# A change to a kernel

A Trainium2 kernel in Tile. Each change is traced through the code before it is run; then its result is given, and at the end why.

## The inputs

From the reference program:

~~~python
D_MODEL = 1024
BATCH = 1
SEQ = 1024
DEPTH = 1
DEC_BATCH = 8
DEC_SEQ = 4
PAST_LEN = 8192
PAGE_SIZE = 128
D_MIX = D_MODEL
D_CONV = D_MIX // 2
CONV_HEADS = 8
D_POOL = D_MIX - D_CONV
POOL_WINDOWS = (2, 4, 8, 16)
N_POOL_GROUPS = len(POOL_WINDOWS)
POOL_GC = D_POOL // N_POOL_GROUPS
POOL_MAX = max(POOL_WINDOWS)
CONV_W = 3
D_IN = 4 * D_CONV + 2 * D_POOL
EPS = 1e-6
kernel_name = "hymba_conv_pool_decoder_step"
_drawn_inputs = setup_inputs
def setup_inputs(seed: int = 0) -> dict:
    key = jax.random.key(seed)
    ks = jax.random.split(key, 12)
    f32 = jnp.float32
    x_prompt = jax.random.normal(ks[0], (BATCH, SEQ, D_MODEL), f32)
    x_sample = jax.random.normal(ks[1], (DEC_BATCH, DEC_SEQ, D_MODEL), f32)
    state_conv = jax.random.normal(ks[2], (DEPTH, DEC_BATCH, CONV_W - 1, D_CONV), f32)
    state_pool = jax.random.normal(ks[3], (DEPTH, DEC_BATCH, POOL_MAX - 1, D_POOL), f32)
    norm_g = 1.0 + 0.02 * jax.random.normal(ks[4], (DEPTH, D_MODEL), f32)
    w_in = jax.random.normal(ks[5], (DEPTH, D_MODEL, D_IN), f32) * D_MODEL ** -0.5
    conv_w = jax.random.normal(ks[6], (DEPTH, CONV_W, D_CONV), f32) * CONV_W ** -0.5
    pool_w = jax.random.normal(ks[7], (DEPTH, N_POOL_GROUPS, POOL_GC, POOL_GC), f32) * POOL_GC ** -0.5
    pool_scale = 1.0 + 0.02 * jax.random.normal(ks[8], (DEPTH, D_POOL), f32)
    w_out = jax.random.normal(ks[9], (DEPTH, D_MIX, D_MODEL), f32) * D_MIX ** -0.5
    final_g = 1.0 + 0.02 * jax.random.normal(ks[10], (D_MODEL,), f32)
    return {"x_prompt": x_prompt, "x_sample": x_sample,
            "state_conv": state_conv, "state_pool": state_pool,
            "norm_g": norm_g, "w_in": w_in, "conv_w": conv_w, "pool_w": pool_w,
            "pool_scale": pool_scale, "w_out": w_out, "final_g": final_g}
def setup_inputs(seed=0):
    import zlib
    import numpy as np
    out = dict(_drawn_inputs(seed))
    spreads = {}
    factors = {}
    for name, (base, spread) in spreads.items():
        noise = np.random.default_rng([zlib.crc32(name.encode()), seed]).standard_normal(out[name].shape)
        drawn = base * np.exp(spread * noise) if base else spread * noise
        out[name] = __import__('jax').numpy.asarray(drawn.astype(out[name].dtype))
    for name, factor in factors.items():
        out[name] = (out[name] * factor).astype(out[name].dtype)
    return out
~~~

## The kernel

This version passes the check below.

~~~python
from contextlib import ExitStack
import concourse.bass as bass
import concourse.tile as tile
from concourse import mybir
from concourse._compat import with_exitstack
F32 = mybir.dt.float32
F32R = mybir.dt.float32r
AF = mybir.ActivationFunctionType
ALU = mybir.AluOpType
ET = mybir.EngineType
P = 128
D = 1024
KD = D // P
KH = KD // 2
SEQ = 1024
NB, NS = 8, 4
NSAMP = NB * NS
TOK = SEQ + NSAMP
NT = 3
TN = TOK // NT
NG = 4
NJ = 4
TAPS = 3
PM = 16
NWARM = 10
EPS = 1e-6
PAIRS = [(("za", 0), ("b", 0)), (("c", 0), ("u", 0)), (("v", 0), ("zb", 0)),
         (("c", 1), ("u", 1)), (("v", 1), ("zb", 1)), (("za", 1), ("b", 1)),
         (("c", 2), ("u", 2)), (("v", 3), ("zb", 3)), (("za", 2), ("b", 2)),
         (("v", 2), ("zb", 2)), (("c", 3), ("u", 3)), (("za", 3), ("b", 3))]
NP = len(PAIRS)
M_ORDER = [t for pair in PAIRS for t in pair]
NF = 2
M_BASE = {"b": 0, "c": 512, "u": 1024, "za": 1536, "v": 2048, "zb": 2560}
E_ORDER = [0, 4, 1, 5, 2, 7, 6, 3]
WF = NF * P + 1
NTT = 5
T0 = NTT * P
TC = TOK - T0
NTOK = (TOK + P - 1) // P
C_CW = 0
C_PS = C_CW + TAPS * NJ
C_CNT = C_PS + NG
C_FG = C_CNT + PM
C_ALL = C_FG + KD
@with_exitstack
def trunk(ctx, tc, xt, xres, xct, w_first, w_in, w_out, pool_w, par, fg, sconv, spool,
          yt, yc_out, nconv_p, npool_p, nconv_s, npool_s):
    nc = tc.nc
    cst = ctx.enter_context(tc.tile_pool(name="cst", bufs=1))
    xp = ctx.enter_context(tc.tile_pool(name="xp", bufs=1))
    wp = ctx.enter_context(tc.tile_pool(name="wp", bufs=1))
    tp = ctx.enter_context(tc.tile_pool(name="tp", bufs=9))
    sp = ctx.enter_context(tc.tile_pool(name="sp", bufs=3))
    sm = ctx.enter_context(tc.tile_pool(name="sm", bufs=2))
    ps = ctx.enter_context(tc.tile_pool(name="ps", bufs=8, space=bass.MemoryType.PSUM))
    cols = [slice(n * TN, (n + 1) * TN) for n in range(NT)]
    both = slice(0, 2 * TN)
    MUL, ADD, SUB = ALU.mult, ALU.add, ALU.subtract
    n0, n1, n2 = cols
    vt = nc.vector.tensor_tensor
    def tmp(name, dtype=F32):
        return tp.tile([P, TOK], dtype, tag="tmp", name=name)
    def snap(name):
        return sp.tile([P, TN], F32, tag="snap", name=name)
    def bank(name):
        return ps.tile([P, 512], F32, tag="ps", name=name)
    def xtile(tag, name):
        return xp.tile([P, 2, KH, TN], F32R, tag=tag, name=name)
    wz = nc.const_aps.tensor(1.0, [P, 512], mybir.dt.bfloat16)
    pw = bank("warm")
    for _ in range(NWARM):
        nc.tensor.matmul(pw, wz[:, 0:P], wz, start=True, stop=True)
    raw = {2: xp.tile([P, KD, TN], F32, tag="xa", name="raw_2"),
           1: xp.tile([P, KD, TN], F32, tag="xc", name="raw_1"),
           0: xp.tile([P, KD, TN], F32, tag="xd", name="raw_0")}
    wfraw = wp.tile([P, KD, WF], F32, tag="wraw", name="wfraw")
    def load_x(n, k, m):
        nc.sync.dma_start(raw[n][:, k:k + m, :], xt[:, n * KD + k:n * KD + k + m, :])
    for k, m in ((0, 1), (1, 1), (2, 1), (3, 2), (5, 3)):
        nc.sync.dma_start(wfraw[:, k:k + m, :], w_first[:, k:k + m, :])
        for n in (2, 0):
            load_x(n, k, m)
    for k in (0, 4):
        load_x(1, k, 4)
    wraw = {}
    def load_w(p):
        t = wp.tile([P, 4, KH * P], F32, tag="tw", name=f"wraw_{p}")
        nc.sync.dma_start(t, w_in[:, 2 * p - 2:2 * p].rearrange("p t (h k) c -> p (t h) (k c)", h=2))
        wraw[p] = t
    load_w(1)
    eps = cst.tile([P, 1], F32, name="eps")
    nc.vector.memset(eps, EPS)
    warm = cst.tile([P, 1], F32, name="warm")
    nc.scalar.activation(warm[:, 0:1], eps, AF.Sqrt)
    ones = tmp("ones")[:, :P]
    nc.vector.memset(ones, 1.0)
    one = cst.tile([P, 1], F32, name="one")
    nc.vector.memset(one, 1.0)
    onesr = cst.tile([P, P], F32R, name="onesr")
    nc.vector.tensor_copy(onesr, ones)
    ident = sm.tile([P, 19 * NB], F32, tag="swin", name="ident")[:, :P]
    nc.gpsimd.memset(ident, 0.0)
    nc.gpsimd.affine_select(out=ident, in_=ident, compare_op=ALU.not_equal, fill=1.0, base=0,
                            pattern=[[-1, P]], channel_multiplier=1)
    ss = cst.tile([P, NTOK], F32, name="ss")
    nc.vector.memset(ss, 1.0)
    part = cst.tile([P, C_ALL], F32, name="part")
    scb = cst.tile([P, NJ, 6 * NB], F32, name="scb")
    spb = cst.tile([P, NG, 19 * NB], F32, name="spb")
    vb = cst.tile([P, PM + TOK], F32, name="vb")
    nc.vector.memset(vb[:, 0:PM], 0.0)
    up = cst.tile([P, 2 + TOK], F32, name="up")
    nc.vector.memset(up[:, 0:2], 0.0)
    ncp = cst.tile([P, NJ, 2], F32, name="ncp")
    npp = cst.tile([P, NG, PM - 1], F32, name="npp")
    R = cst.tile([P, TOK], F32, name="R")
    R2 = cst.tile([P, TOK], F32, name="R2")
    gain = cst.tile([P, KD], F32, name="gain")
    def split2(hi, lo, src):
        nc.scalar.activation(hi, src, AF.Copy)
        nc.vector.tensor_tensor(lo, src, hi.bitcast(F32), op=ALU.subtract)
    def split(dst, src):
        split2(dst[:, 0], dst[:, 1], src)
    A11, A12, A22 = xtile("xe", "A11"), xtile("xf", "A12"), xtile("xg", "A22")
    A21 = xtile("xb", "A21")
    pl = [xtile("xh", "pl_0"), xtile("xi", "pl_1")]
    blocks = {(0, 0): A11, (0, 1): A12, (1, 0): A21, (1, 1): A22, (2, 0): pl[0], (2, 1): pl[1]}
    def split_x(n, k, m):
        dst = blocks[n, k // KH]
        ks = slice(k % KH, k % KH + m)
        split2(dst[:, 0, ks], dst[:, 1, ks], raw[n][:, k:k + m])
    def wtile(i, shape, name, dtype=F32R):
        return wp.tile(shape, dtype, tag=f"wt{i}", name=name)
    w0 = [wtile(h, [P, 2, KH, 2 * P], f"w0_{h}") for h in range(2)]
    def prep_w0(k):
        t, q = w0[k // KH], k % KH
        src, g = wfraw[:, k, :2 * P], wfraw[:, k, 2 * P:]
        nc.scalar.activation(t[:, 0, q], src, AF.Copy, scale=g)
        nc.vector.scalar_tensor_tensor(t[:, 1, q], src, g, t[:, 0, q].bitcast(F32),
                                       op0=ALU.mult, op1=ALU.subtract)
    pm = {}
    def project_first(n, k):
        if k == 0:
            for i in range(2):
                pm[i, n] = bank(f"pm_{i}_{n}")[:, :TN]
        for s, (a, b) in enumerate(((0, 0), (1, 0), (0, 1))):
            for i in range(2):
                nc.tensor.matmul(pm[i, n], w0[k // KH][:, a, k % KH, i * P:(i + 1) * P],
                                 blocks[n, k // KH][:, b, k % KH],
                                 start=k == 0 and s == 0, stop=k == KD - 1 and s == 2)
    unit = {}
    tw = {}
    def gain_w(p, ks=range(KD)):
        for k in ks:
            t = wraw[p][:, 0::2] if k < KH else wraw[p][:, 1::2]
            t = t[:, :, k % KH * P:(k % KH + 1) * P]
            nc.scalar.activation(t, t, AF.Copy, scale=gain[:, k:k + 1])
    def make_t(p, steps=(0, 1)):
        w = wraw[p]
        if 0 in steps:
            tw[p] = wp.tile([P, 4, KH * P], F32, tag="wraw", name=f"tw_{p}")
        t = tw[p]
        if 0 in steps:
            vt(t[:, 0:2], w[:, 2:4], w[:, 0::2], op=SUB)
        if 1 in steps:
            vt(t[:, 2], w[:, 3], t[:, 0], op=SUB)
            vt(t[:, 3], w[:, 1], t[:, 2], op=SUB)
    slot = {}
    def make_unit(p, u):
        if p not in slot:
            q = slot[p - 1]
            slot[p] = {"a": q["spare"], "d": q["a"], "c": q["c"], "b": q["d"], "spare": q["b"]}
        t = wtile(slot[p][u], [P, 2, 2, KH * P], f"w{u}_{p}")
        src = {"a": wraw, "b": wraw, "c": tw, "d": tw}[u][p][:, 0:2 if u in "ac" else 4][:, -2:]
        split(t, src)
        unit[p, u] = t
    WHERE = {"B21": ("a", 1), "B11": ("a", 0), "B12": ("b", 0), "B22": ("b", 1),
             "T1": ("c", 0), "T3": ("c", 1), "T2": ("d", 0), "T4": ("d", 1)}
    def block(pt, p, w, x, first, last):
        u, i = WHERE[w]
        t = unit[p, u]
        seq = [(k, a, b) for k in range(KH) for a, b in ((0, 1), (1, 0))]
        seq += [(k, 0, 0) for k in range(KH)]
        for s, (k, a, b) in enumerate(seq):
            nc.tensor.matmul(pt, t[:, a, i, k * P:(k + 1) * P], x[:, b, k],
                             start=first and s == 0, stop=last and s == len(seq) - 1,
                             skip_group_check=True)
    def load_rows(t, xk):
        nc.sync.dma_start(xk, xres[t * P:(t + 1) * P])
        return xk
    def square_rows(t, xk):
        nc.scalar.activation(xk, xk, AF.Square, accum_out=ss[:, t:t + 1])
    REST = 2 * TN - T0
    def squares_head(acc):
        sh = vb[:, PM:PM + KD * REST].rearrange("p (k c) -> p k c", k=KD)
        nc.scalar.activation(sh, raw[1][:, :, TN - REST:], AF.Square)
        return sh
    def sums_head(acc, sh):
        vt(sh[:, :4], sh[:, :4], sh[:, 4:], op=ADD)
        vt(sh[:, :2], sh[:, :2], sh[:, 2:4], op=ADD)
        vt(acc[:, :REST], sh[:, 0], sh[:, 1], op=ADD)
    def squares_last():
        sq = []
        for k in range(0, KD, 3):
            t = tmp(f"sq_{k}").rearrange("p (k c) -> p k c", c=TN)[:, :min(3, KD - k)]
            nc.scalar.activation(t, raw[2][:, k:min(k + 3, KD)], AF.Square)
            sq.append(t)
        return sq
    def sums_last(acc, sq):
        out = acc[:, REST:TC]
        vt(sq[0], sq[0], sq[1], op=ADD)
        vt(sq[0][:, :2], sq[0][:, :2], sq[2], op=ADD)
        yield
        vt(out, sq[0][:, 0], sq[0][:, 1], op=ADD)
        vt(out, out, sq[0][:, 2], op=ADD)
    def sums_rest(acc):
        pt = bank("rest")
        for t in range(NTT, NTOK):
            m = min(P, TOK - t * P)
            i = t - NTT
            nc.tensor.matmul(pt[:m, i:i + 1], acc[:, i * P:i * P + m], one, start=True, stop=True)
        nc.scalar.copy(ss[:, NTT:NTOK - 1], pt[:, :NTOK - 1 - NTT])
        nc.scalar.copy(ss[:NSAMP, NTOK - 1:], pt[:NSAMP, NTOK - 1 - NTT:NTOK - NTT])
    def rows():
        mru = sm.tile([P, 3, NTOK], F32, tag="mru", bufs=1, name="mru")
        ms, r, u = mru[:, 0], mru[:, 1], mru[:, 2]
        nc.vector.tensor_scalar(ms, ss, 1.0 / D, EPS, op0=ALU.mult, op1=ALU.add)
        nc.scalar.activation(u, ms, AF.Sqrt)
        nc.vector.reciprocal(r, u)
        nc.vector.tensor_tensor(u, ms, r, op=ALU.mult)
        nc.vector.tensor_tensor(u, u, r, op=ALU.mult)
        nc.vector.tensor_scalar(u, u, -0.5, 1.5, op0=ALU.mult, op1=ALU.add)
        nc.vector.tensor_tensor(r, r, u, op=ALU.mult)
        rh = sm.tile([P, NTOK], F32R, tag="rh", bufs=1, name="rh")
        nc.scalar.activation(rh, r, AF.Copy)
        vt(u, r, rh.bitcast(F32), op=ALU.subtract)
        dh, dl = (tp.tile([P, TOK], F32R, tag="tmp", name=f"diag_{a}") for a in range(2))
        for t in range(NTOK):
            m = min(P, TOK - t * P)
            nc.scalar.activation(dh[:, t * P:t * P + m], ident[:, :m], AF.Copy, scale=rh[:, t:t + 1].bitcast(F32))
            nc.vector.tensor_scalar(dl[:, t * P:t * P + m], ident[:, :m], u[:, t:t + 1], None, op0=ALU.mult)
        return dh, dl
    def rows_out(diag):
        for n in range(NT):
            pt = bank(f"pr_{n}")[:, :TN]
            for a in (1, 0):
                nc.tensor.matmul(pt, onesr, diag[a][:, cols[n]], start=a == 1, stop=a == 0)
            nc.scalar.copy(R[:, cols[n]], pt)
        nc.scalar.activation(R2, R, AF.Square)
    def sums_row(sums, name):
        w = sums.shape[1]
        pt = bank(f"pr_{name}")[:, :w]
        two = [tp.tile([P, TOK], F32R, tag="tmp", name=f"two_{a}_{name}")[:, :w] for a in range(2)]
        split2(two[0], two[1], sums)
        for a in (1, 0):
            nc.tensor.matmul(pt, onesr, two[a], start=a == 1, stop=a == 0)
        return pt
    def rows_rsqrt(out, pt, name):
        t = tp.tile([P, 512], F32, tag="tmp", name=f"rt_{name}")[:, :pt.shape[1]]
        nc.scalar.activation(t, pt, AF.Sqrt, scale=1.0 / D, bias=eps[:, 0:1])
        nc.vector.reciprocal(out, t)
        nc.vector.scalar_tensor_tensor(t, pt, D * EPS, out, op0=ALU.add, op1=ALU.mult)
        nc.vector.tensor_tensor(t, t, out, op=ALU.mult)
        nc.vector.tensor_scalar(t, t, -0.5 / D, 1.5, op0=ALU.mult, op1=ALU.add)
        nc.vector.tensor_tensor(out, out, t, op=ALU.mult)
    def silu(z):
        nc.scalar.activation(z, z, AF.Silu)
    done = []
    spill = []
    def finish_mix(m, name):
        done.append(m)
        if len(done) < KD:
            d = tc.dram_tile([P, TOK], F32, name=f"spill_{name}")
            nc.sync.dma_start(d, m)
            spill.append(d)
    pooled = {}
    szb = {}
    pws = cst.tile([P, 2, NG, P], F32R, name="pws")
    def after_v(g):
        w = 2 << g
        nc.scalar.copy(spb[:, g, 15 * NB:], vb[:, PM + SEQ:])
        nc.scalar.copy(npp[:, g, :], vb[:, PM + SEQ - 15:PM + SEQ])
        a, sa = vb, spb[:, g, :]
        bufs = [tmp(f"win_{g}_{z}") for z in range(min(g + 1, 2))]
        sbufs = [sm.tile([P, 19 * NB], F32, tag="swin", name=f"swin_{g}_{z}") for z in range(min(g + 1, 2))]
        st = 0
        for l in range(g + 1):
            s = 1 << l
            lo2 = 2 * s
            o, so = bufs[l % 2], sbufs[l % 2]
            nc.vector.tensor_tensor(o[:, lo2:PM + SEQ], a[:, lo2:PM + SEQ], a[:, lo2 - s:PM + SEQ - s], op=ALU.add)
            st += s
            nc.vector.tensor_tensor(so[:, st * NB:], sa[:, st * NB:], sa[:, (st - s) * NB:(19 - s) * NB], op=ALU.add)
            a, sa = o, so
        pt = tmp(f"pl_{g}")
        nc.vector.scalar_tensor_tensor(pt[:, 0:SEQ], a[:, PM:PM + SEQ], 1.0 / w, vb[:, PM:PM + SEQ],
                                       op0=ALU.mult, op1=ALU.subtract)
        nc.vector.scalar_tensor_tensor(pt[:, SEQ:], sa[:, 15 * NB:], 1.0 / w, spb[:, g, 15 * NB:],
                                       op0=ALU.mult, op1=ALU.subtract)
        e = w - 1
        ft = sm.tile([P, PM], F32, tag="first", bufs=1, name=f"first_{g}")
        nc.vector.tensor_tensor(ft[:, :e], a[:, PM:PM + e], part[:, C_CNT:C_CNT + e], op=ALU.mult)
        nc.vector.tensor_tensor(pt[:, 0:e], ft[:, :e], vb[:, PM:PM + e], op=ALU.subtract)
        two = [tmp(f"pooled_{g}_{a}", F32R) for a in range(2)]
        split2(two[0], two[1], pt)
        pooled[g] = two
    def pool_linear(g):
        m = tmp(f"yb_{g}")
        for n in range(NT):
            pt = bank(f"pp_{g}_{n}")
            for s, (a, b) in enumerate(((0, 1), (1, 0), (0, 0))):
                nc.tensor.matmul(pt[:, :TN], pws[:, a, g, :], pooled[g][b][:, cols[n]],
                                 start=(s == 0), stop=(s == 2))
            nc.vector.scalar_tensor_tensor(m[:, cols[n]], pt[:, :TN], part[:, C_PS + g:C_PS + g + 1],
                                           szb[g][:, cols[n]], op0=ALU.mult, op1=ALU.mult)
        finish_mix(m, f"b_{g}")
    keep = {}
    def after_u(j):
        nc.scalar.copy(scb[:, j, 2 * NB:], up[:, 2 + SEQ:])
        nc.scalar.copy(ncp[:, j, :], up[:, SEQ:SEQ + 2])
        yc = tmp(f"yc_{j}")
        cw = [part[:, C_CW + 4 * t + j:C_CW + 4 * t + j + 1] for t in range(TAPS)]
        nc.scalar.activation(yc[:, :SEQ], up[:, 0:SEQ], AF.Copy, scale=cw[0])
        nc.scalar.activation(yc[:, SEQ:], scb[:, j, 0:NSAMP], AF.Copy, scale=cw[0])
        for t in (1, 2):
            nc.vector.scalar_tensor_tensor(yc[:, :SEQ], up[:, t:t + SEQ], cw[t], yc[:, :SEQ],
                                           op0=ALU.mult, op1=ALU.add)
            nc.vector.scalar_tensor_tensor(yc[:, SEQ:], scb[:, j, t * NB:t * NB + NSAMP], cw[t],
                                           yc[:, SEQ:], op0=ALU.mult, op1=ALU.add)
        vt(yc, yc, R, op=MUL)
        keep["yc"] = yc
    begun = {}
    def first_a(p):
        a = bank(f"a_{p}")[:, :TN]
        s1 = snap(f"s1_{p}")
        block(a, p, "B11", A11, True, False)
        nc.scalar.copy(s1, a)
        begun[p] = a, s1
    def strassen(p, S1, S2, S3, S4, hooks):
        (q, j), (_, _) = PAIRS[p]
        if q == "v":
            left = vb[:, PM:]
            right = szb[j] = tmp(f"szb_{j}")
            scale = R
        elif q == "c":
            left, right = tmp(f"t_{j}"), tmp(f"um_{j}")
            scale = R2
        else:
            left, right = tmp(f"z_{j}"), tmp(f"y_{j}")
            scale = R
        def plain(i, name):
            pt = bank(name)[:, :TN]
            block(pt, p, ("B11", "B12")[i], pl[0], True, False)
            block(pt, p, ("B21", "B22")[i], pl[1], False, True)
            return pt
        if p not in begun:
            first_a(p)
        a, s1 = begun[p]
        b = bank(f"b_{p}")[:, :TN]
        block(b, p, "T2", S2, True, False)
        t1 = snap(f"t1_{p}")
        vt(t1, b, s1, op=ADD)
        c = bank(f"c_{p}")[:, :TN]
        block(c, p, "T1", S1, True, False)
        pL = plain(0, f"l_{p}")
        hooks.get("rest", lambda: None)()
        late = "rows" in hooks
        if not late:
            vt(left[:, n2], pL, scale[:, n2], op=MUL)
        block(a, p, "B21", A12, False, True)
        if not late:
            vt(left[:, n0], a, scale[:, n0], op=MUL)
        block(b, p, "T3", S3, False, False)
        t2 = snap(f"t2_{p}")
        vt(t2, b, s1, op=ADD)
        vt(right[:, n1], c, t2, op=ADD)
        hooks["early"]()
        hooks.get("rows", lambda: None)()
        pR = plain(1, f"r_{p}")
        if late:
            vt(left[:, n2], pL, scale[:, n2], op=MUL)
            vt(left[:, n0], a, scale[:, n0], op=MUL)
        if q == "v":
            vt(right[:, n2], pR, R[:, n2], op=MUL)
        elif q == "c":
            vt(up[:, 2 + 2 * TN:], pR, left[:, n2], op=MUL)
        else:
            nc.scalar.copy(right[:, n2], pR)
        hooks["middle"]()
        block(b, p, "T4", A22, False, True)
        vt(left[:, n1], b, s1, op=ADD)
        vt(left[:, n1], left[:, n1], scale[:, n1], op=MUL)
        block(c, p, "B22", S4, False, True)
        vt(right[:, n0], c, t1, op=ADD)
        hooks["late"]()
        if q == "v":
            after_v(j)
            vt(right[:, both], right[:, both], R[:, both], op=MUL)
            silu(right)
        elif q == "c":
            vt(up[:, 2:2 + 2 * TN], right[:, both], left[:, both], op=MUL)
            after_u(j)
        else:
            silu(left)
            vt(left, left, keep["yc"], op=MUL)
            vt(right, right, left, op=MUL)
            finish_mix(right, f"a_{j}")
    heads = [tmp("z_0"), tmp("y_0")]
    with tc.manual_schedule(engines={ET.PE, ET.Activation, ET.DVE, ET.Pool}):
        for k in range(KD):
            prep_w0(k)
            for n in (2, 0):
                split_x(n, k, 1)
                project_first(n, k)
        nc.vector.tensor_copy(gain.rearrange("p (k o) -> p k o", o=1), wfraw[:, :, 2 * P:])
        nc.sync.dma_start(part, par)
        xk = [load_rows(t, q[:, :D]) for t, q in enumerate((R, R2, up[:, 2:]))]
        slot[1] = {"a": 2, "b": 3, "d": 4, "c": 0}
        slot[2] = {"a": 1, "d": 2, "c": 0, "b": 4, "spare": 3}
        acc = tmp("acc")
        for k in range(0, KD, 2):
            split_x(1, k, 2)
        for k in range(KD):
            project_first(1, k)
        sh = squares_head(acc)
        S3f, S2f, S1f = raw[1][:, :KH], raw[1][:, KH:], raw[0][:, :KH]
        vt(S3f, raw[0][:, :KH], raw[1][:, :KH], op=SUB)
        vt(S2f, raw[1][:, KH:], S3f, op=SUB)
        vt(S1f, raw[0][:, :KH], S2f, op=ADD)
        gain_w(1)
        make_unit(1, "a")
        make_t(1)
        make_unit(1, "b")
        load_w(2)
        for n in (2, 0):
            for i in range(2):
                nc.scalar.copy(heads[i][:, cols[n]], pm[i, n])
        sq = squares_last()
        make_unit(1, "d")
        S4f = [tp.tile([P, 2, TN], F32, tag="tmp", name=f"S4f_{h}") for h in range(2)]
        for h in range(2):
            ks = slice(2 * h, 2 * h + 2)
            vt(S4f[h], raw[0][:, KH:][:, ks], S2f[:, ks], op=SUB)
        S2 = xtile("xa", "S2")
        split(S2, S2f)
        S3 = xtile("xb", "S3")
        split(S3, S3f)
        t_0, um = tmp("t_0"), up[:, 2:]
        def plain1(i):
            pt = bank(f"lr{i}_1")[:, :TN]
            block(pt, 1, ("B11", "B12")[i], pl[0], True, False)
            block(pt, 1, ("B21", "B22")[i], pl[1], False, True)
            return pt
        pL = plain1(0)
        pa, pb, pc = (bank(f"{q}_1")[:, :TN] for q in "abc")
        s1, t1, t2 = t_0[:, n1], um[:, n0], um[:, n1]
        block(pa, 1, "B11", A11, True, False)
        nc.scalar.copy(s1, pa)
        make_unit(1, "c")
        gain_w(2, range(0, KH))
        S1 = xtile("xc", "S1")
        split(S1, S1f)
        gain_w(2, range(KH, KD))
        make_unit(2, "a")
        square_rows(2, xk[2])
        pR = plain1(1)
        block(pa, 1, "B21", A12, False, True)
        block(pb, 1, "T2", S2, True, False)
        vt(t1, pb, s1, op=ADD)
        S4 = xtile("xd", "S4")
        for h in range(2):
            ks = slice(2 * h, 2 * h + 2)
            split2(S4[:, 0, ks], S4[:, 1, ks], S4f[h])
        make_t(2, (0,))
        for i in range(2):
            nc.scalar.copy(heads[i][:, n1], pm[i, 1])
        block(pc, 1, "T1", S1, True, False)
        nc.scalar.copy(t_0[:, n2], pL)
        nc.scalar.copy(t_0[:, n0], pa)
        square_rows(0, xk[0])
        xk.append(load_rows(3, xk[0]))
        block(pb, 1, "T3", S3, False, False)
        vt(t2, pb, s1, op=ADD)
        make_t(2, (1,))
        vt(um[:, n1], pc, t2, op=ADD)
        make_unit(2, "d")
        first_a(2)
        block(pb, 1, "T4", A22, False, True)
        vt(t_0[:, n1], pb, s1, op=ADD)
        make_unit(2, "c")
        block(pc, 1, "B22", S4, False, True)
        vt(um[:, n0], pc, t1, op=ADD)
        square_rows(1, xk[1])
        xk.append(load_rows(4, xk[1]))
        make_unit(2, "b")
        for t in (3, 4):
            square_rows(t, xk[t])
        for _ in sums_last(acc, sq):
            pass
        sums_head(acc, sh)
        vt(up[:, 2 + 2 * TN:], pR, t_0[:, n2], op=MUL)
        vt(up[:, 2:2 + 2 * TN], um[:, both], t_0[:, both], op=MUL)
    diag = []
    nc.sync.dma_start(scb[:, :, 0:2 * NB], sconv)
    nc.sync.dma_start(spb[:, :, 0:15 * NB], spool)
    def scale_u():
        vt(up[:, 2:], up[:, 2:], R2, op=MUL)
        after_u(0)
        pwraw = tmp("pwraw")[:, :NG * P].rearrange("p (g c) -> p g c", c=P)
        nc.sync.dma_start(pwraw, pool_w)
        split(pws, pwraw)
    def scale_z():
        z, y = heads
        vt(z, z, R, op=MUL)
        silu(z)
        vt(z, z, yc_0, op=MUL)
        vt(y, y, z, op=MUL)
        finish_mix(y, "a_0")
    def rest():
        sums_rest(acc)
        diag.extend(rows())
    def rows_2():
        rows_out(diag)
    yc_0 = None
    def pair(p):
        nxt = p + 1 < NP
        def early():
            if nxt:
                load_w(p + 1)
                gain_w(p + 1)
                make_t(p + 1)
                make_unit(p + 1, "a")
        def middle():
            if nxt:
                make_unit(p + 1, "d")
                make_unit(p + 1, "c")
        def late():
            if nxt:
                make_unit(p + 1, "b")
            if p == 3:
                scale_z()
        hooks = {"early": early, "middle": middle, "late": late}
        if p == 2:
            hooks.update(rest=rest, rows=rows_2)
        strassen(p, S1, S2, S3, S4, hooks)
        if p == 2:
            nonlocal yc_0
            scale_u()
            yc_0 = keep["yc"]
        if PAIRS[p - 1][0][0] == "v":
            pool_linear(PAIRS[p - 1][0][1])
    with tc.manual_schedule(engines={ET.PE}):
        for p in range(2, NP):
            pair(p)
    nc.sync.dma_start(npool_p, npp)
    nc.sync.dma_start(npool_s, spb[:, :, 4 * NB:])
    nc.sync.dma_start(nconv_p, ncp)
    nc.sync.dma_start(nconv_s, scb[:, :, 4 * NB:])
    wo, mix = {}, {}
    fgt = vb[:, :D]
    nc.sync.dma_start(fgt, fg.partition_broadcast(P))
    WO_TAG = [(wp, "wraw"), (wp, "tw")]
    WO_TAG += [(wp, f"wt{slot[NP - 1][u]}") for u in ("spare", "a", "c", "d", "b")] + [(xp, "xd")]
    MIX_TAG = ["xe", "xc", "xa", "xf", "xb", "xh", "xi", "xg"]
    for k in range(KD):
        pool, tag = WO_TAG[k]
        wr = tp.tile([P, D], F32, tag="tmp", name=f"woraw_{k}")
        nc.sync.dma_start(wr, w_out[:, k])
        wo[k] = pool.tile([P, 2, D], F32R, tag=tag, name=f"wo_{k}")
        split(wo[k], wr)
        if k < KD - 1:
            mr = tmp(f"mixraw_{k}")
            nc.sync.dma_start(mr, spill[k])
        else:
            mr = done[k]
        mix[k] = xp.tile([P, 2, TOK], F32R, tag=MIX_TAG[k], name=f"mix_{k}")
        split(mix[k], mr)
    PASSES = ((1, 0), (0, 1), (0, 0))
    zt = {}
    def load_zt(t):
        zt[t] = tp.tile([P, D], F32, tag="tmp", name=f"zt_{t}")
        nc.sync.dma_start(zt[t], xres[t * P:(t + 1) * P])
    def pieces(t):
        cut = (0, 512, 768, 1024) if t == NTT - 1 else (0, 512, 1024)
        return [(slice(a, b), bank(f"po_{t}_{a}")[:, :b - a]) for a, b in zip(cut, cut[1:])]
    def out_mm(c, pt, t, k):
        for s, (a, b) in enumerate(PASSES):
            nc.tensor.matmul(pt, mix[k][:, b, t * P:(t + 1) * P], wo[k][:, a, c],
                             start=(k == 0 and s == 0), stop=(k == KD - 1 and s == 2))
    def out_tail(t, pcs):
        z = zt[t]
        last = t == NTT - 1
        ss = sm.tile([P, 3], F32, tag="ss", name=f"ss_{t}")
        for i, (c, pt) in enumerate(pcs):
            nc.vector.tensor_tensor(z[:, c], pt, z[:, c], op=ALU.add)
            nc.scalar.activation(pt, z[:, c], AF.Square, accum_out=ss[:, i:i + 1])
        rest = sm.tile([P, 2], F32, tag="rest", name=f"rest_{t}")
        if len(pcs) == 3:
            nc.vector.tensor_tensor(rest[:, 1:2], ss[:, 0:1], ss[:, 1:2], op=ALU.add)
        head = rest[:, 1:2] if len(pcs) == 3 else ss[:, 0:1]
        nc.vector.tensor_scalar(rest[:, 0:1], head, 1.0 / D, EPS, op0=ALU.mult, op1=ALU.add)
        nc.vector.tensor_scalar(rest[:, 1:2], rest[:, 0:1], -0.5, None, op0=ALU.mult)
        if last:
            for c, _ in pcs[:-1]:
                nc.vector.tensor_tensor(z[:, c], z[:, c], fgt[:, c], op=ALU.mult)
            G, H = 384, pcs[-1][0].start
            zg = tp.tile([P, D - H], F32, tag="tmp", name="zg")
            nc.gpsimd.tensor_tensor(zg, z[:, H:], fgt[:, H:], op=ALU.mult)
        i = len(pcs) - 1
        four = sm.tile([P, 4], F32, tag="four", name=f"four_{t}")
        s1, h, r, u = (four[:, q:q + 1] for q in range(4))
        nc.scalar.activation(s1, ss[:, i:i + 1], AF.Sqrt, scale=1.0 / D, bias=rest[:, 0:1])
        nc.vector.scalar_tensor_tensor(h, ss[:, i:i + 1], -0.5 / D, rest[:, 1:2], op0=ALU.mult, op1=ALU.add)
        nc.vector.reciprocal(r, s1)
        nc.vector.tensor_scalar(u, r, r[:, 0:1], h[:, 0:1], op0=ALU.mult, op1=ALU.mult)
        nc.vector.scalar_tensor_tensor(r, u, 1.5, r, op0=ALU.add, op1=ALU.mult)
        rows = slice(t * P, (t + 1) * P)
        if last:
            nc.vector.tensor_scalar(z[:, :G], z[:, :G], r[:, 0:1], None, op0=ALU.mult)
            nc.scalar.activation(z[:, G:H], z[:, G:H], AF.Copy, scale=r[:, 0:1])
            nc.vector.tensor_scalar(z[:, H:], zg, r[:, 0:1], None, op0=ALU.mult)
            nc.sync.dma_start(yt[rows, :G], z[:, :G])
            nc.scalar.dma_start(yt[rows, G:], z[:, G:])
        else:
            nc.vector.scalar_tensor_tensor(z, z, r[:, 0:1], fgt, op0=ALU.mult, op1=ALU.mult)
            nc.sync.dma_start(yt[rows], z)
    zc = {}
    def load_zc(d):
        t = tp.tile([P, 2, TC], F32, tag="tmp", name=f"zc_{d}")
        nc.sync.dma_start(t, xct[:, d:d + 2, :])
        for q in range(2):
            zc[d + q] = t[:, q, :]
        zc[d, 2] = t
    first = [0, 1, 2]
    for t in first:
        load_zt(t)
    pcs = {t: pieces(t) for t in first}
    for k in range(KD):
        for t in first:
            for c, pt in pcs[t]:
                out_mm(c, pt, t, k)
    for t in first:
        out_tail(t, pcs[t])
    for d in range(0, KD, 2):
        load_zc(d)
    accc = R2[:, :TC]
    for d in range(KD):
        pt = bank(f"pc_{d}")[:, :TC]
        for k in range(KD):
            for s, (a, b) in enumerate(PASSES):
                nc.tensor.matmul(pt, wo[k][:, a, d * P:(d + 1) * P], mix[k][:, b, T0:],
                                 start=(k == 0 and s == 0), stop=(k == KD - 1 and s == 2))
        nc.vector.tensor_tensor(zc[d], pt, zc[d], op=ALU.add)
        if d == 0:
            nc.scalar.activation(accc, zc[d], AF.Square)
        else:
            nc.scalar.activation(pt, zc[d], AF.Square)
            nc.vector.tensor_tensor(accc, pt, accc, op=ALU.add)
    def chan_tail():
        rc = R[:, :TC]
        rows_rsqrt(rc, sums_row(accc, "c"), "c")
        for d0, m in ((0, 2), (2, 2), (4, 2), (6, 2)):
            for d in range(d0, d0 + m):
                nc.vector.scalar_tensor_tensor(zc[d], zc[d], part[:, C_FG + d:C_FG + d + 1], rc,
                                               op0=ALU.mult, op1=ALU.mult)
            nc.sync.dma_start(yc_out[:, d0:d0 + m, :], zc[d0, m])
    for t in range(len(first), NTT):
        load_zt(t)
    for t in range(len(first), NTT):
        p2 = pieces(t)
        for i, (c, pt) in enumerate(p2):
            for k in range(KD):
                out_mm(c, pt, t, k)
            if t == len(first) and i == 0:
                chan_tail()
        out_tail(t, p2)
_INS = [
    ("xt", (P, NT * KD, TN)), ("xres", (T0, D)), ("xct", (P, KD, TC)), ("w_first", (P, KD, WF)),
    ("w_in", (P, len(M_ORDER) - NF, KD, P)),
    ("w_out", (P, KD, D)), ("pool_w", (P, NG, P)), ("par", (P, C_ALL)), ("fg", (D,)),
    ("sconv", (P, NJ, 2 * NB)), ("spool", (P, NG, 15 * NB)),
]
_OUTS = [
    ("yt", (T0, D)), ("yc", (P, KD, TC)), ("nconv_p", (P, NJ, 2)), ("npool_p", (P, NG, PM - 1)),
    ("nconv_s", (P, NJ, 2 * NB)), ("npool_s", (P, NG, 15 * NB)),
]
def _lay_out(x_prompt, x_sample, state_conv, state_pool, norm_g, w_in, conv_w, pool_w,
             pool_scale, w_out, final_g):
    import numpy as np
    f = lambda a: np.asarray(a, dtype=np.float32)
    x = np.concatenate([f(x_prompt)[0], f(x_sample).transpose(1, 0, 2).reshape(NSAMP, D)], axis=0)
    xt = x.reshape(NT, TN, KD, P).transpose(3, 0, 2, 1).reshape(P, NT * KD, TN)
    xct = x[T0:].reshape(TC, KD, P).transpose(2, 1, 0)
    w = f(w_in)[0]
    wi = np.stack([
        w[:, M_BASE[q] + i * P:M_BASE[q] + (i + 1) * P].reshape(KD, P, P).transpose(1, 0, 2)
        for q, i in M_ORDER], axis=1)
    wf = np.concatenate([wi[:, :NF].transpose(0, 2, 1, 3).reshape(P, KD, NF * P),
                         f(norm_g)[0].reshape(KD, P).T[:, :, None]], axis=2)
    wo = f(w_out)[0].reshape(KD, P, D)[E_ORDER].transpose(1, 0, 2)
    par = np.concatenate([
        f(conv_w)[0].reshape(TAPS * NJ, P).T,
        f(pool_scale)[0].reshape(NG, P).T,
        np.broadcast_to((1.0 / np.arange(1, PM + 1)).astype(np.float32), (P, PM)),
        f(final_g).reshape(KD, P).T,
    ], axis=1)
    sc = f(state_conv)[0].reshape(NB, 2, NJ, P).transpose(3, 2, 1, 0).reshape(P, NJ, 2 * NB)
    sp = f(state_pool)[0].reshape(NB, 15, NG, P).transpose(3, 2, 1, 0).reshape(P, NG, 15 * NB)
    arrays = dict(xt=xt, xres=x[:T0], xct=xct, w_first=wf, w_in=wi[:, NF:], w_out=wo,
                  pool_w=f(pool_w)[0].transpose(1, 0, 2), par=par, fg=f(final_g), sconv=sc, spool=sp)
    return {f"in_{n}_dram": np.ascontiguousarray(arrays[n]) for n, _ in _INS}
def _give_back(r):
    import numpy as np
    yt, yc, ncp, npp, ncs, nps = (np.asarray(r[f"out_{n}_dram"]) for n, _ in _OUTS)
    c = np.ascontiguousarray
    y = np.concatenate([yt, yc.transpose(2, 1, 0).reshape(TC, D)], axis=0)
    return (
        c(y[:SEQ].reshape(1, SEQ, D)),
        c(y[SEQ:].reshape(NS, NB, D).transpose(1, 0, 2)),
        c(ncp.transpose(2, 1, 0).reshape(1, 1, 2, NJ * P)),
        c(npp.transpose(2, 1, 0).reshape(1, 1, 15, NG * P)),
        c(ncs.reshape(P, NJ, 2, NB).transpose(3, 2, 1, 0).reshape(1, NB, 2, NJ * P)),
        c(nps.reshape(P, NG, 15, NB).transpose(3, 2, 1, 0).reshape(1, NB, 15, NG * P)),
    )
def kernel(**inputs):
    import concourse.bacc as _bacc
    from concourse.bass_utils import run_bass_kernel_spmd as _run
    arrays = _lay_out(**inputs)
    nc = _bacc.Bacc("TRN2", target_bir_lowering=False, num_devices=1, dynamic_dma_scratch_size=1024)
    args = [nc.dram_tensor(f"in_{n}_dram", s, F32, kind="ExternalInput").ap() for n, s in _INS]
    args += [nc.dram_tensor(f"out_{n}_dram", s, F32, kind="ExternalOutput").ap() for n, s in _OUTS]
    with tile.TileContext(nc) as tc:
        trunk(tc, *args)
    r = _run(nc, [arrays], core_ids=[0])
    return _give_back(r.results[0])
~~~

## The check

Each version is built for the chip and then run in the instruction-level simulator with its race detector on. The run must end, and the outputs must be finite and agree with the reference within bounds. A version can fail by a data race, a semaphore race, a deadlock, NaN or inf, wrong values, a read of memory that it has not written, or a refusal by the build. The simulator fills memory that was never written with NaN and refuses most reads of bytes that still belong to an earlier tile. Tile gives a tile its slot at its first write; tiles of one tag take their slots in the order in which the code first writes them, while other ready work may be reordered; a deadlock over slots is found when the kernel is built.

## Change 1, to the kernel above

~~~diff
--- before.py
+++ after.py
@@ -584,7 +584,26 @@
     def pieces(t):
         cut = (0, 512, 768, 1024) if t == NTT - 1 else (0, 512, 1024)
         return [(slice(a, b), bank(f"po_{t}_{a}")[:, :b - a]) for a, b in zip(cut, cut[1:])]
+    res = {}
+    def split_residual(t, c):
+        w = c.stop - c.start
+        two = [sp.tile([P, TN], F32R, tag="snap", name=f"res_{a}")[:, :w] for a in range(2)]
+        eye = sp.tile([P, TN], F32R, tag="snap", name="eye")[:, :P]
+        eyef = sm.tile([P, 19 * NB], F32, tag="swin", name="eyef")[:, :P]
+        nc.gpsimd.memset(eyef, 0.0)
+        nc.gpsimd.affine_select(out=eyef, in_=eyef, compare_op=ALU.not_equal, fill=1.0, base=0,
+                                pattern=[[-1, P]], channel_multiplier=1)
+        nc.vector.tensor_copy(eye, eyef)
+        split2(two[0], two[1], zt[t][:, c])
+        res[t] = two, eye
     def out_mm(c, pt, t, k):
+        if k == 0 and t in res and c.stop == D:
+            two, eye = res[t]
+            for a in (1, 0):
+                nc.tensor.matmul(pt, eye, two[a], start=a == 1, stop=False)
+            for s, (a, b) in enumerate(PASSES):
+                nc.tensor.matmul(pt, mix[k][:, b, t * P:(t + 1) * P], wo[k][:, a, c], start=False, stop=False)
+            return
         for s, (a, b) in enumerate(PASSES):
             nc.tensor.matmul(pt, mix[k][:, b, t * P:(t + 1) * P], wo[k][:, a, c],
                              start=(k == 0 and s == 0), stop=(k == KD - 1 and s == 2))
@@ -593,6 +612,10 @@
         last = t == NTT - 1
         ss = sm.tile([P, 3], F32, tag="ss", name=f"ss_{t}")
         for i, (c, pt) in enumerate(pcs):
+            if t in res and c.stop == D:
+                nc.scalar.activation(up[:, :c.stop - c.start], pt, AF.Square, accum_out=ss[:, i:i + 1])
+                vt(z[:, c], pt, fgt[:, c], op=MUL)
+                continue
             nc.vector.tensor_tensor(z[:, c], pt, z[:, c], op=ALU.add)
             nc.scalar.activation(pt, z[:, c], AF.Square, accum_out=ss[:, i:i + 1])
         rest = sm.tile([P, 2], F32, tag="rest", name=f"rest_{t}")
@@ -605,8 +628,6 @@
             for c, _ in pcs[:-1]:
                 nc.vector.tensor_tensor(z[:, c], z[:, c], fgt[:, c], op=ALU.mult)
             G, H = 384, pcs[-1][0].start
-            zg = tp.tile([P, D - H], F32, tag="tmp", name="zg")
-            nc.gpsimd.tensor_tensor(zg, z[:, H:], fgt[:, H:], op=ALU.mult)
         i = len(pcs) - 1
         four = sm.tile([P, 4], F32, tag="four", name=f"four_{t}")
         s1, h, r, u = (four[:, q:q + 1] for q in range(4))
@@ -619,7 +640,7 @@
         if last:
             nc.vector.tensor_scalar(z[:, :G], z[:, :G], r[:, 0:1], None, op0=ALU.mult)
             nc.scalar.activation(z[:, G:H], z[:, G:H], AF.Copy, scale=r[:, 0:1])
-            nc.vector.tensor_scalar(z[:, H:], zg, r[:, 0:1], None, op0=ALU.mult)
+            nc.vector.tensor_scalar(z[:, H:], z[:, H:], r[:, 0:1], None, op0=ALU.mult)
             nc.sync.dma_start(yt[rows, :G], z[:, :G])
             nc.scalar.dma_start(yt[rows, G:], z[:, G:])
         else:
@@ -667,6 +688,7 @@
             nc.sync.dma_start(yc_out[:, d0:d0 + m, :], zc[d0, m])
     for t in range(len(first), NTT):
         load_zt(t)
+    split_residual(NTT - 1, slice(768, D))
     for t in range(len(first), NTT):
         p2 = pieces(t)
         for i, (c, pt) in enumerate(p2):
~~~

### Trace

1. The hunks, in the diff's order.
- Hunk 1a adds `res` and `split_residual(t, c)`. It makes two `[P, TN]` F32R tiles and `eye` under `sp` tag "snap" (bufs=3), and `eyef` under `sm` tag "swin" (bufs=2). It reads `zt[t][:, c]`.
- Hunk 1b gives `out_mm` a branch for k == 0 with `c.stop == D`: two identity matmuls, then three ordinary passes.
- Hunk 2 gives `out_tail` a branch for the same piece. ACT squares `pt` into `up[:, :256]`, and DVE writes `z[:, c] = pt * fgt[:, c]`.
- Hunk 3 removes `zg` (tag "tmp") and its GpSimd multiply.
- Hunk 4 makes the last scaling read `z[:, H:]` in place.
- Hunk 5 calls `split_residual(NTT - 1, slice(768, D))` after `load_zt(3)` and `load_zt(4)`.

2. Names and widths. NTT = 5, so t = 4 and `w` = 1024 - 768 = 256, which fits TN = 352. `eye` takes 128 of 352 columns, and `eyef` takes 128 of 19*8 = 152. `zt[4]` is a [P, 1024] tile whose DMA is issued by `load_zt(4)` before the call. `zt = {}` is executed before any call, so the closure resolves. The tags keep their tile sizes: 1408 bytes for "snap" and 608 for "swin". Space does not grow.

3. Can the three "snap" tiles deadlock? The writes come in the order `tensor_copy(eye, eyef)`, hi, lo. The previous holders are the `s1`, `t1` and `t2` tiles of pair 11. Their last readers are `vt(left[:, n1], b, s1, op=ADD)` and `vt(right[:, n0], c, t1, op=ADD)`, plus the read of `t2` in `vt(right[:, n1], c, t2, op=ADD)`. All of these precede the final projection. Three slots hold three tiles, and nothing later asks for the tag. The line `bufs=3` closes it.

4. The "swin" slot. The last users are the window tiles of `after_v`; the last "v" pair is p = 9, (v,2). The original `ident` was last read in `rows()` at p = 2. `eyef` takes a freed slot and is released after `tensor_copy`. No later "swin" tile exists, so this closes.

5. The "tmp" slots, bufs = 9. After the weight and mix loads come `zt_0..2` (3), `zc_0,2,4,6` (4), `zt_3` and `zt_4` (2), which makes 9. Then `two_0_c`, `two_1_c` and `rt_c` need three more, which come from `zt_0..2` once their output DMAs finish. Those belong to `out_tail(0..2)`, earlier in the code and independent of `split_residual`. `split_residual` holds `zt_4` no longer than `out_tail(4)` does anyway. Could ACT stall on the `zt_4` split in front of work that frees its slot? `zt_4` can take the ninth slot without waiting for `zt_0..2`, and older "tmp" tiles (`woraw`, `mixraw`, `done[7]`) are freed by the earlier `split` calls. There is no cycle. Removing `zg` only lowers demand.

6. Contents of `eye`. GpSimd sets `eyef` to 0. Then `affine_select` with `pattern=[[-1, P]], channel_multiplier=1` evaluates p - j, keeps the 0 where that is not equal to 0, and fills 1.0 on the diagonal. This is the form that built `ident`, over 128 columns. Both GpSimd instructions touch the same partitions on the same cores, so the cross-core hazard does not arise, and Tile adds the semaphores. The DVE copy writes F32R from F32, and 0 and 1 are exact in it.

7. Residual halves. `split2(two[0], two[1], zt[t][:, c])` writes hi on ACT, then lo = src - hi on DVE, with `hi.bitcast(F32)` on a sliced tile as in `sums_row`. Each operand starts at partition 0, so the different-quadrant hazard between two SBUF inputs does not arise. All 256 columns of both are written before the matmuls.

8. The accumulation group for t = 4. `cut` is (0, 512, 768, 1024). Only the third piece has stop 1024, and the first two take the old path with start at k = 0, s = 0. Third piece at k = 0:
- a = 1: `matmul(pt, eye, two[1], start=True, stop=False)`.
- a = 0: start=False, adding hi.
- The three passes of k = 0 follow with start=False, stop=False, then `return`.

At a middle trip, k = 4, `start=(k == 0 and s == 0)` is False and the matmuls add. At k = 7, s = 2, stop is True. The first matmul has M = 128, so it covers all four quadrants and all 256 columns; per the Trainium skill's PSUM page, later matmuls without `first_mm` then add where the bit is set. Each piece has its own bank through `bank()`, so no other group clears these bits. The total is lo + hi + projection, since eye.T @ x = x. Operands are [128,128] and [128,256], both F32R in SBUF, and the output is fp32 in one bank.

9. Does the branch catch another t or c? For t = 0..3 pieces also end at 1024, but `t in res` is false for them because only key 4 is stored. In the channel section `out_mm` is not used.

10. The tail. For i = 2, ACT reads `pt` and writes `up[:, :256]`, with `accum_out=ss[:, 2:3]`. `up` is a `cst` tile of 1058 columns whose last readers are in `after_u(3)`, and this write is scratch that nobody reads. Then DVE reads the same PSUM bank. Would ACT and DVE collide there, which the PSUM page says raises an error even for two reads? Tile's same-bank tracking on one tensor serialises the two engines, so the access is ordered.

11. `z[:, 768:]` is overwritten by `vt(z[:, c], pt, fgt[:, c], op=MUL)`. Its earlier readers are the two `split2` instructions on the same tile, and Tile records that WAR. One PSUM tensor input with one SBUF input is legal on DVE. `fgt` is `vb[:, :D]`, fully loaded by DMA.

12. Is fg applied twice or missed? `for c, _ in pcs[:-1]` multiplies columns 0..767, and the new line multiplies 768..1023. H = 768, and the final line scales `z[:, H:]` by r in place at identical addresses. The result is (res + proj) * fg * r. The sum of squares uses `pt` before fg, as needed. `rest[:, 1:2]` = ss0 + ss1, and ss2 enters through `ss[:, i:i + 1]` with i = 2. All three columns are written.

13. Removed block: `zg` had one writer and one reader, and both are gone. The ACT-queue DMA of `z[:, G:]` reads columns 384..1023, written by ACT (384..767) and DVE (768..1023), and Tile adds both waits. The write through the `up` scratch leaves no dangling consumer.

14. Precision: the residual enters as hi + lo, the same two-way split used for `mix` and `wo`, so its error is of the order of the dropped lo remainder. That is no larger than the dropped lo*lo product terms of the matmuls.

15. Weighing. No fault was found. The riskiest new access is the seeded PSUM group with its altered start flags. It is closed by `start=a == 1` on the first issued matmul and `start=False` on the k = 0 passes. The next riskiest is slot reuse of "snap", closed by exactly three tiles in three slots. The forecast is that the version ends with finite, matching outputs.

Verdict before the run: it passes the check (chance of passing: 93 in 100).

### Result

The version passed the check.

## Why change 1 passed

A near version deadlocked:

~~~text
DeadlockException: Deadlock detected!
Tile two_0_c_3208 (needed by I-3210, InstActivation from kernel.py::121) is waiting for a slot of tag 'tmp' of pool 'tp' (bufs=9); all of that tag's slots are held by eye_3172, res_0_3170, res_1_3171, zc_0_2935, zc_2_2937, zc_4_2939, zc_6_2941, zt_3_3166, zt_4_3168.
If the tiles on a line above must be live at the same time, raise bufs= for their tag or give some of them another tag.
  line 756, in kernel: with tile.TileContext(nc) as tc:
~~~

From that version to this one:

~~~diff
--- before.py
+++ after.py
@@ -588,7 +588,7 @@
     def split_residual(t, c):
         w = c.stop - c.start
-        two = [tp.tile([P, TOK], F32R, tag="tmp", name=f"res_{a}")[:, :w] for a in range(2)]
-        eye = tp.tile([P, TOK], F32R, tag="tmp", name="eye")[:, :P]
-        eyef = tmp("eyef")[:, :P]
+        two = [sp.tile([P, TN], F32R, tag="snap", name=f"res_{a}")[:, :w] for a in range(2)]
+        eye = sp.tile([P, TN], F32R, tag="snap", name="eye")[:, :P]
+        eyef = sm.tile([P, 19 * NB], F32, tag="swin", name="eyef")[:, :P]
         nc.gpsimd.memset(eyef, 0.0)
         nc.gpsimd.affine_select(out=eyef, in_=eyef, compare_op=ALU.not_equal, fill=1.0, base=0,
@@ -614,6 +614,5 @@
         for i, (c, pt) in enumerate(pcs):
             if t in res and c.stop == D:
-                zg = tp.tile([P, c.stop - c.start], F32, tag="tmp", name="zg")
-                nc.scalar.activation(zg, pt, AF.Square, accum_out=ss[:, i:i + 1])
+                nc.scalar.activation(up[:, :c.stop - c.start], pt, AF.Square, accum_out=ss[:, i:i + 1])
                 vt(z[:, c], pt, fgt[:, c], op=MUL)
                 continue
~~~

The tightest place is tag "tmp" at the channel tail. When `chan_tail` runs, `zc_0`, `zc_2`, `zc_4`, `zc_6`, `zt_3` and `zt_4` hold six of the nine slots. Three remain for `two_0_c`, `two_1_c` and `rt_c`, once `zt_0` to `zt_2` are released. The line `sp.tile([P, TN], F32R, tag="snap", ...)` puts the two residual halves in another tag, and `eye` goes there too. That tag has `bufs=3`, and its earlier tiles are finished.

The near version wrote these three tiles in "tmp". Its message lists exactly `eye`, `res_0` and `res_1` beside the same six, so `two_0_c` found no slot. The message does not print the rest of the cycle. It follows, likely, from the code and the rule that tiles of one tag are first written in code order. The residual tiles are last read by matmuls into the third bank of tile 4. That bank is first written after `bank("pr_c")`, whose matmuls read `two_0_c`. `zt_3` and `zt_4` wait for later banks of the same tag, and the `zc` tiles wait for the channel tail itself.

The seeded accumulation also holds. The first identity matmul has `start=a == 1`, and all later ones in that bank have start False.

The trace in hindsight. The forecast was right. Steps 3 and 5 together decide it: nine "tmp" tiles, three more supplied by `zt_0..2`, and three residual tiles kept in "snap". Step 15 ranks the seeded PSUM group above slot reuse, while the near version's run shows that the choice of tag was the live risk; the trace never asked what the same three tiles would do in "tmp". Step 14's size for the dropped remainder is a guess without a figure. The pass settles the slot doubts and the numerical one within the check's bounds. It does not settle the same-bank ACT and DVE reads of step 10 on a chip, which rest on Tile's serialisation and were not run there.

To carry over. When a change adds tiles that stay live across a later section, count that section's slots in each tag with them included, and check whether their last reader comes after a tile of another tag that the section must fill first.
